# Scheduling of the sum-of-squares activations among the z-gate weight splits and v copies on the scalar engine, in the GDN projection block

A Trainium2 kernel in raw Bass, reviewed for correctness before it was run.

## The reference

~~~python
import jax, jax.numpy as jnp
from jax import lax
import numpy as np
D_MODEL = 1024
BATCH = 1
SEQ = 512
DEPTH = 2
N_A_LAYERS = DEPTH // 2
N_B_LAYERS = DEPTH - N_A_LAYERS
GDN_HEADS = 8
GDN_DK = 128
GDN_DV = 128
D_QK = GDN_HEADS * GDN_DK
D_VA = GDN_HEADS * GDN_DV
GDN_CONV_CH = 2 * D_QK + D_VA
GDN_IN = 2 * D_QK + 2 * D_VA + 2 * GDN_HEADS
CONV_WIDTH = 4
CHUNK = 64
MLA_HEADS = 8
Q_LORA = 512
KV_LORA = 256
D_NOPE = 128
D_ROPE = 64
D_V = 128
ROPE_THETA = 10000.0
Q_BLOCK = 128
N_EXPERTS = 64
TOP_K = 8
N_GROUPS = 8
TOPK_GROUPS = 4
D_EXPERT = 256
D_SHARED = 256
ROUTED_SCALE = 2.5
EXPERT_BLOCK = 128
DN_ALPHA = (2 * DEPTH) ** 0.25
DN_BETA = (8 * DEPTH) ** -0.25
EPS = 1e-6
LN_EPS = 1e-5
F32 = jnp.float32
kernel_name = 'yoco_gdn_mla_moe_deepnorm'
def layer_norm(x, g, b):
    xf = x.astype(F32)
    mu = jnp.mean(xf, -1, keepdims=True)
    var = jnp.mean(jnp.square(xf - mu), -1, keepdims=True)
    return ((xf - mu) * lax.rsqrt(var + LN_EPS) * g + b).astype(x.dtype)
def rms_norm(x, w):
    xf = x.astype(F32)
    return (xf * lax.rsqrt(jnp.mean(xf * xf, -1, keepdims=True) + EPS) * w).astype(x.dtype)
def l2_norm(x):
    return x * lax.rsqrt(jnp.sum(x * x, -1, keepdims=True) + EPS)
def rope_tables(L):
    inv = 1.0 / (ROPE_THETA ** (jnp.arange(0, D_ROPE, 2, dtype=F32) / D_ROPE))
    ang = jnp.arange(L, dtype=F32)[:, None] * inv[None, :]
    return jnp.cos(ang), jnp.sin(ang)
def apply_rope(x, cos, sin):
    x1, x2 = jnp.split(x.astype(F32), 2, axis=-1)
    return jnp.concatenate([x1 * cos - x2 * sin, x2 * cos + x1 * sin], -1).astype(x.dtype)
def causal_dwconv_silu(x, w):
    C = x.shape[-1]
    y = lax.conv_general_dilated(x, w[:, None, :].astype(x.dtype), window_strides=(1,),
                                 padding=[(CONV_WIDTH - 1, 0)],
                                 dimension_numbers=('NWC', 'WIO', 'NWC'),
                                 feature_group_count=C)
    return jax.nn.silu(y)
def chunk_gated_delta_rule(q, k, v, g, beta):
    B, L, H, DK = q.shape
    DV = v.shape[-1]
    N = L // CHUNK
    def chunks(t):
        t = t.reshape((B, N, CHUNK, H) + t.shape[3:])
        return jnp.moveaxis(t, (1, 3), (0, 2))
    q, k, v, g, beta = (chunks(t) for t in (q, k, v, g, beta))
    g = jnp.cumsum(g, axis=-1)
    pos = jnp.arange(CHUNK)
    incl = pos[:, None] >= pos[None, :]
    strict = pos[:, None] > pos[None, :]
    decay = jnp.exp(jnp.where(incl, g[..., :, None] - g[..., None, :], -jnp.inf))
    kb = k * beta[..., None]
    lower = jnp.where(strict, jnp.einsum('nbhid,nbhjd->nbhij', kb, k) * decay, 0.0)
    rhs = jnp.concatenate([v * beta[..., None], kb * jnp.exp(g)[..., None]], -1)
    sol = lax.linalg.triangular_solve(jnp.eye(CHUNK, dtype=F32) + lower, rhs,
                                      left_side=True, lower=True, unit_diagonal=True)
    u, w = sol[..., :DV], sol[..., DV:]
    attn = jnp.einsum('nbhid,nbhjd->nbhij', q, k) * decay
    def step(S, inp):
        qc, kc, uc, wc, gc, ac = inp
        v_new = uc - jnp.einsum('bhck,bhkv->bhcv', wc, S)
        o = (jnp.einsum('bhck,bhkv->bhcv', qc * jnp.exp(gc)[..., None], S)
             + jnp.einsum('bhij,bhjv->bhiv', ac, v_new))
        g_last = gc[..., -1:]
        S = (S * jnp.exp(g_last)[..., None]
             + jnp.einsum('bhck,bhcv->bhkv', kc * jnp.exp(g_last - gc)[..., None], v_new))
        return S, o
    S0 = jnp.zeros((B, H, DK, DV), F32)
    _, o = lax.scan(step, S0, (q, k, u, w, g, attn))
    return jnp.moveaxis(o, (0, 2), (1, 3)).reshape(B, L, H, DV)
def gated_deltanet(x, w_in, conv_w, A_log, dt_bias, onorm_w, w_out):
    B, L, _ = x.shape
    H = GDN_HEADS
    proj = x @ w_in
    qkv, z, a, b = jnp.split(proj, [GDN_CONV_CH, GDN_CONV_CH + D_VA, GDN_CONV_CH + D_VA + H], axis=-1)
    qkv = causal_dwconv_silu(qkv, conv_w)
    q, k, v = jnp.split(qkv, [D_QK, 2 * D_QK], axis=-1)
    q = l2_norm(q.reshape(B, L, H, GDN_DK).astype(F32)) * (GDN_DK ** -0.5)
    k = l2_norm(k.reshape(B, L, H, GDN_DK).astype(F32))
    v = v.reshape(B, L, H, GDN_DV).astype(F32)
    beta = jax.nn.sigmoid(b.astype(F32))
    g = -jnp.exp(A_log.astype(F32)) * jax.nn.softplus(a.astype(F32) + dt_bias.astype(F32))
    o = chunk_gated_delta_rule(q, k, v, g, beta)
    o = rms_norm(o, onorm_w) * jax.nn.silu(z.reshape(B, L, H, GDN_DV).astype(F32))
    return o.reshape(B, L, D_VA).astype(x.dtype) @ w_out
def shared_mla_kv(h, w_dkv, kv_norm_w, w_ukv, cos, sin):
    B, L, _ = h.shape
    ckv = h @ w_dkv
    c = rms_norm(ckv[..., :KV_LORA], kv_norm_w)
    k_rope = apply_rope(ckv[..., KV_LORA:], cos, sin)
    kv = (c @ w_ukv).reshape(B, L, MLA_HEADS, D_NOPE + D_V)
    return kv[..., :D_NOPE], k_rope, kv[..., D_NOPE:]
def mla_attention(x, w_dq, qnorm_w, w_uq, w_o, k_nope, k_rope, v, cos, sin):
    B, L, _ = x.shape
    q = (rms_norm(x @ w_dq, qnorm_w) @ w_uq).reshape(B, L, MLA_HEADS, D_NOPE + D_ROPE)
    q_nope = q[..., :D_NOPE]
    q_rope = apply_rope(q[..., D_NOPE:], cos[:, None], sin[:, None])
    nb = L // Q_BLOCK
    scale = (D_NOPE + D_ROPE) ** -0.5
    kpos = jnp.arange(L)
    def blocks(t):
        return jnp.moveaxis(t.reshape((B, nb, Q_BLOCK) + t.shape[2:]), 1, 0)
    def attend(args):
        qn, qr, i = args
        s = (jnp.einsum('bqhd,bkhd->bhqk', qn, k_nope)
             + jnp.einsum('bqhd,bkd->bhqk', qr, k_rope)).astype(F32) * scale
        qpos = i * Q_BLOCK + jnp.arange(Q_BLOCK)
        s = jnp.where(kpos[None, :] <= qpos[:, None], s, -jnp.inf)
        p = jax.nn.softmax(s, axis=-1).astype(v.dtype)
        return jnp.einsum('bhqk,bkhd->bqhd', p, v)
    o = lax.map(attend, (blocks(q_nope), blocks(q_rope), jnp.arange(nb)))
    return jnp.moveaxis(o, 0, 1).reshape(B, L, MLA_HEADS * D_V) @ w_o
def swiglu(x, wg, wu, wd):
    return (jax.nn.silu(x @ wg) * (x @ wu)) @ wd
def route(xf, w_router, bias):
    T = xf.shape[0]
    scores = jax.nn.sigmoid((xf @ w_router).astype(F32))
    biased = scores + bias.astype(F32)
    grouped = biased.reshape(T, N_GROUPS, N_EXPERTS // N_GROUPS)
    group_score = lax.top_k(grouped, 2)[0].sum(-1)
    _, top_groups = lax.top_k(group_score, TOPK_GROUPS)
    group_mask = jax.nn.one_hot(top_groups, N_GROUPS, dtype=F32).sum(1) > 0
    expert_mask = jnp.repeat(group_mask, N_EXPERTS // N_GROUPS, axis=-1)
    _, idx = lax.top_k(jnp.where(expert_mask, biased, -jnp.inf), TOP_K)
    w = jnp.take_along_axis(scores, idx, axis=-1)
    w = w / (w.sum(-1, keepdims=True) + 1e-20) * ROUTED_SCALE
    return idx, w
def routed_experts(xf, idx, w, w_gate, w_up, w_down):
    T, D = xf.shape
    A = T * TOP_K
    n_blocks = -(-A // EXPERT_BLOCK) + N_EXPERTS
    flat_e = idx.reshape(A)
    order = jnp.argsort(flat_e)
    e_sorted = flat_e[order]
    counts = jnp.bincount(flat_e, length=N_EXPERTS)
    padded = (counts + EXPERT_BLOCK - 1) // EXPERT_BLOCK * EXPERT_BLOCK
    pad_end = jnp.cumsum(padded)
    pad_start = pad_end - padded
    start = jnp.cumsum(counts) - counts
    dest = pad_start[e_sorted] + jnp.arange(A) - start[e_sorted]
    slot_tok = jnp.full((n_blocks * EXPERT_BLOCK,), T, jnp.int32).at[dest].set((order // TOP_K).astype(jnp.int32))
    slot_w = jnp.zeros((n_blocks * EXPERT_BLOCK,), F32).at[dest].set(w.reshape(A)[order])
    block_e = jnp.minimum(jnp.searchsorted(pad_end, jnp.arange(n_blocks) * EXPERT_BLOCK, side='right'),
                          N_EXPERTS - 1)
    x_pad = jnp.concatenate([xf, jnp.zeros((1, D), xf.dtype)], axis=0)
    def step(acc, inp):
        tok, wt, e = inp
        y = swiglu(x_pad[tok], w_gate[e], w_up[e], w_down[e]).astype(F32) * wt[:, None]
        return acc.at[tok].add(y), None
    acc, _ = lax.scan(step, jnp.zeros((T + 1, D), F32),
                      (slot_tok.reshape(n_blocks, EXPERT_BLOCK), slot_w.reshape(n_blocks, EXPERT_BLOCK), block_e))
    return acc[:T]
def moe_ffn(x, w_router, router_bias, w_gate, w_up, w_down, ws_gate, ws_up, ws_down):
    B, L, D = x.shape
    xf = x.reshape(B * L, D)
    idx, w = route(xf, w_router, router_bias)
    y = routed_experts(xf, idx, w, w_gate, w_up, w_down) + swiglu(xf, ws_gate, ws_up, ws_down).astype(F32)
    return y.astype(x.dtype).reshape(B, L, D)
def setup_inputs(seed: int = 0) -> dict:
    key = jax.random.key(seed)
    keys = iter(jax.random.split(key, 40))
    D = D_MODEL
    NA, NB = N_A_LAYERS, N_B_LAYERS
    def nrm(shape, scale):
        return jax.random.normal(next(keys), shape, F32) * scale
    def gain(shape):
        return 1.0 + nrm(shape, 0.02)
    a_col_scale = jnp.concatenate([jnp.ones((2 * D_QK,), F32), jnp.full((D_VA,), DN_BETA, F32),
                                   jnp.ones((D_VA + 2 * GDN_HEADS,), F32)])
    dt = jnp.exp(jax.random.uniform(next(keys), (NA, GDN_HEADS), F32,
                                    minval=float(np.log(1e-3)), maxval=float(np.log(1e-1))))
    ukv_col_scale = jnp.tile(jnp.concatenate([jnp.ones((D_NOPE,), F32), jnp.full((D_V,), DN_BETA, F32)]), MLA_HEADS)
    return {
        'x': jax.random.normal(next(keys), (BATCH, SEQ, D), F32),
        'a_w_in': nrm((NA, D, GDN_IN), D ** -0.5) * a_col_scale,
        'a_conv_w': nrm((NA, CONV_WIDTH, GDN_CONV_CH), CONV_WIDTH ** -0.5),
        'a_A_log': jnp.log(jax.random.uniform(next(keys), (NA, GDN_HEADS), F32, minval=1.0, maxval=16.0)),
        'a_dt_bias': dt + jnp.log(-jnp.expm1(-dt)),
        'a_onorm_w': gain((NA, GDN_DV)),
        'a_w_out': nrm((NA, D_VA, D), D_VA ** -0.5 * DN_BETA),
        'b_w_dq': nrm((NB, D, Q_LORA), D ** -0.5),
        'b_qnorm_w': gain((NB, Q_LORA)),
        'b_w_uq': nrm((NB, Q_LORA, MLA_HEADS * (D_NOPE + D_ROPE)), Q_LORA ** -0.5),
        'b_w_o': nrm((NB, MLA_HEADS * D_V, D), (MLA_HEADS * D_V) ** -0.5 * DN_BETA),
        'kv_w_dkv': nrm((D, KV_LORA + D_ROPE), D ** -0.5),
        'kv_norm_w': gain((KV_LORA,)),
        'kv_w_ukv': nrm((KV_LORA, MLA_HEADS * (D_NOPE + D_V)), KV_LORA ** -0.5) * ukv_col_scale,
        'ln1_g': gain((DEPTH, D)),
        'ln1_b': nrm((DEPTH, D), 0.02),
        'ln2_g': gain((DEPTH, D)),
        'ln2_b': nrm((DEPTH, D), 0.02),
        'moe_w_router': nrm((DEPTH, D, N_EXPERTS), D ** -0.5),
        'moe_router_bias': nrm((DEPTH, N_EXPERTS), 0.01),
        'moe_w_gate': nrm((DEPTH, N_EXPERTS, D, D_EXPERT), D ** -0.5),
        'moe_w_up': nrm((DEPTH, N_EXPERTS, D, D_EXPERT), D ** -0.5),
        'moe_w_down': nrm((DEPTH, N_EXPERTS, D_EXPERT, D), D_EXPERT ** -0.5 * DN_BETA),
        'moe_ws_gate': nrm((DEPTH, D, D_SHARED), D ** -0.5),
        'moe_ws_up': nrm((DEPTH, D, D_SHARED), D ** -0.5),
        'moe_ws_down': nrm((DEPTH, D_SHARED, D), D_SHARED ** -0.5 * DN_BETA),
    }
def reference(x, a_w_in, a_conv_w, a_A_log, a_dt_bias, a_onorm_w, a_w_out,
              b_w_dq, b_qnorm_w, b_w_uq, b_w_o, kv_w_dkv, kv_norm_w, kv_w_ukv,
              ln1_g, ln1_b, ln2_g, ln2_b, moe_w_router, moe_router_bias,
              moe_w_gate, moe_w_up, moe_w_down, moe_ws_gate, moe_ws_up, moe_ws_down):
    L = x.shape[1]
    cos, sin = rope_tables(L)
    h = x
    k_nope = k_rope = v = None
    for layer in range(DEPTH):
        if layer < N_A_LAYERS:
            i = layer
            mix = gated_deltanet(h, a_w_in[i], a_conv_w[i], a_A_log[i], a_dt_bias[i], a_onorm_w[i], a_w_out[i])
        else:
            i = layer - N_A_LAYERS
            mix = mla_attention(h, b_w_dq[i], b_qnorm_w[i], b_w_uq[i], b_w_o[i], k_nope, k_rope, v, cos, sin)
        h = layer_norm(DN_ALPHA * h + mix, ln1_g[layer], ln1_b[layer])
        ffn = moe_ffn(h, moe_w_router[layer], moe_router_bias[layer], moe_w_gate[layer], moe_w_up[layer],
                      moe_w_down[layer], moe_ws_gate[layer], moe_ws_up[layer], moe_ws_down[layer])
        h = layer_norm(DN_ALPHA * h + ffn, ln2_g[layer], ln2_b[layer])
        if layer == N_A_LAYERS - 1:
            k_nope, k_rope, v = shared_mla_kv(h, kv_w_dkv, kv_norm_w, kv_w_ukv, cos, sin)
    return h
_drawn_inputs = setup_inputs
def setup_inputs(seed=0):
    import zlib
    import numpy as np
    out = dict(_drawn_inputs(seed))
    spreads = {}
    factors = {'b_qnorm_w': 8.0, 'kv_norm_w': 8.0}
    for name, (base, spread) in spreads.items():
        noise = np.random.default_rng([zlib.crc32(name.encode()), seed]).standard_normal(out[name].shape)
        drawn = base * np.exp(spread * noise) if base else spread * noise
        out[name] = __import__('jax').numpy.asarray(drawn.astype(out[name].dtype))
    for name, factor in factors.items():
        out[name] = (out[name] * factor).astype(out[name].dtype)
    return out
~~~

## The kernel before

This version passed the check below.

Parts that the change does not touch are left out, as marked.

~~~python
from contextlib import ExitStack
import numpy as np
import concourse.bass as bass
from concourse import mybir
F32 = mybir.dt.float32
F32R = mybir.dt.float32r
U32 = mybir.dt.uint32
I32 = mybir.dt.int32
ALU = mybir.AluOpType
ACT = mybir.ActivationFunctionType
AX = mybir.AxisListType
P = 128
T = 512
TT = T // P
D = 1024
KD = D // P
H = 8
HG = 4
CHUNK = 128
CHUNKS = P // CHUNK
CONV = 4
N_QKV = 3 * H
Q_LORA = 512
KQ = Q_LORA // P
KV_LORA = 256
KC = KV_LORA // P
D_ROPE = 64
RH = D_ROPE // 2
QH = P + D_ROPE
E = 64
GROUPS = 8
PER = E // GROUPS
TOP_GROUPS = 4
FE = 256
RING = 6
SLOTS_IN_RING = 12
EXPERT_SLOTS = ((0, 1, 2), (6, 7, 8), (3, 4, 5), (9, 10, 11))
UNIT = 2048
HALF = UNIT // 2
LOADED = 32
CAP = P
ROWS_MOVED = (64, 80, P)
SLOTS = CAP // 2
CH_GU = 4
CH = 1024
ROUTED_SCALE = 2.5
ALPHA = 4 ** 0.25
EPS = 1e-6
LN_EPS = 1e-5
NEG = -3.0e38
LEVELS = 7
ATT_SCALE = QH ** -0.5
(C_ID, C_CUM, C_INCL, C_AFTER, C_ONES, C_CAUSAL, C_TOK, C_LOW, C_M0, C_MT) = range(10)
N_CONST = C_MT + LEVELS
# ... lines 55 to 80 left out
def build(nc, a, out):
    ctx = ExitStack()
    with ctx:
        def sb(name, shape, dt=F32, scope=ctx):
            return scope.enter_context(nc.sbuf_tensor(name, shape, dt))
        def sem(name):
            return Count(ctx.enter_context(nc.semaphore(name)))
        def sb_both(name, shape, scope=ctx):
            with nc.sbuf_tensor(name + "_r", shape, F32R) as as_f32r:
                pass
            return sb(name, shape, scope=scope), as_f32r
        bank = [ctx.enter_context(nc.psum_tensor(f"bank{i}", [P, 512], F32)) for i in range(8)]
        h_rows = nc.dram_tensor("h_rows", (T, D + E), F32).ap()
        moe_sum = nc.dram_tensor("moe_sum", (T, D), F32).ap()
        gain_row = nc.dram_tensor("gain_row", (2, TT, H, P), F32).ap()
# ... lines 96 to 160 left out
        for j in range(4):
            add_unit(rows_pk(a["a_w_in"][0], 3072 + 256 * j, 256), 256, qkv_w_lo, 2 * N_QKV + KD * (j // 2 + 1), next_slot())
        UNIT_OUT, UNIT_ROUTER, UNIT_SHARED, UNIT_EXPERT = [0, 0], [0, 0], [0, 0], [0, 0]
        def tail_units(layer, w_out):
# ... lines 165 to 189 left out
        UNIT_DKV = len(units)
        DKV = (KV_LORA + D_ROPE) // 2
        for j in range(2):
            add_unit(rows_pk(a["kv_w_dkv"], DKV * j, DKV), DKV, ckv_ready, TT, next_slot())
        UNIT_DQ = len(units)
        for j in range(2):
            add_unit(rows_pk(a["b_w_dq"][0], 256 * j, 256), 256, cq_ready, TT * (j + 1), next_slot())
        UNIT_UKV = len(units)
        for j in range(2):
            add_unit(rows_kp(a["kv_w_ukv"], 1024 * j, 1024), 1024, ukv_ready, 8 * (j + 1), next_slot())
        UNIT_UQ = len(units)
# ... lines 201 to 267 left out
                n = 2 * tt + half
                act.wait_ge(hT_ready.sem, hT_ready.base + n + 1)
                nc.scalar.copy(hT[:, half * 4:half * 4 + 4, tt * P:(tt + 1) * P], heads(bank[6 + half][:, :])).then_inc(hT_copied.sem, 1)
        def act_store_rows(act, tt):
            link(act, "act", nc.scalar.copy(y_rows[:, tt, :].rearrange("p (k q) -> p k q", k=KD), resid[:, tt, :].rearrange("p (q k) -> p k q", k=KD)))
            act.dma_start(h_rows[tt * P:(tt + 1) * P, 0:D], y_rows[:, tt, :]).then_inc(rows_stored.sem, 16)
        def pe_router(pe, layer, tt):
            if tt == 0:
                unit_wait(pe, UNIT_ROUTER[layer])
            w = unit_flat(UNIT_ROUTER[layer], KD * E).rearrange("p (k e) -> p k e", e=E)
            for k in range(KD):
                if k % 4 == 0:
                    pe.wait_ge(hT_copied.sem, hT_copied.base + 2 * tt + k // 4 + 1)
                last = nc.tensor.matmul(bank[2][:, tt * E:(tt + 1) * E], lhsT=hT[:, k, tt * P:(tt + 1) * P], rhs=w[:, k, :], start=k == 0, stop=k == KD - 1)
            if tt == TT - 1:
                last.then_inc(router_ready.sem, 1)
        def resid_block(tt, k):
            return resid[:, tt, :].rearrange("p (q k) -> p k q", k=KD)[:, k, :]
        ln_done = sem("ln_done")
        shift_done = sem("shift_done")
        trT_copied = sem("trT_copied")
        var_ready = sem("var_ready")
        std_ready = sem("std_ready")
        def dve_layer_norm(v, tt, stats, gain, bias):
            s = stats[:, tt, :]
            for half in range(2):
                last = nc.vector.bn_stats(s[:, 6 * half:6 * half + 6], resid[:, tt, half * 512:(half + 1) * 512])
            link(v, "dve", last)
            nc.vector.bn_aggr(s[:, 12:14], s[:, 0:12]).then_inc(var_ready.sem, 1)
            v.wait_ge(std_ready.sem, std_ready.base + tt + 1)
            link(v, "dve", nc.vector.reciprocal(s[:, 14:15], s[:, 14:15]))
            r = resid[:, tt, :]
            link(v, "dve", nc.vector.scalar_tensor_tensor(out=r, in0=r, scalar=s[:, 12:13], in1=gain[:, :], op0=ALU.subtract, op1=ALU.mult))
            nc.vector.scalar_tensor_tensor(out=r, in0=r, scalar=s[:, 14:15], in1=bias[:, :], op0=ALU.mult, op1=ALU.add).then_inc(ln_done.sem, 1)
        def act_layer_norm(act, tt, stats):
            act.wait_ge(var_ready.sem, var_ready.base + tt + 1)
            nc.scalar.activation(stats[:, tt, 14:15], stats[:, tt, 13:14], ACT.Sqrt, bias=eps_col[:, 1:2]).then_inc(std_ready.sem, 1)
        gdn = ExitStack()
        qkT, qkT_r = sb_both("qkT", [P, 2 * H, T], scope=gdn)
        v_tok = sb("v_tok", [P, TT, H, P], scope=gdn)
        z_gate = ring[:, 6:8, :].rearrange("p a (b d) -> p (a b) d", d=D)
        g_tok = sb("g_tok", [P, TT, H], scope=gdn)
        beta = sb("beta", [P, TT, H], scope=gdn)
        k_gain = sb("k_gain", [P, TT, H], scope=gdn)
        k_norm = sb("k_norm", [P, TT, H], scope=gdn)
        q_gain = sb("q_gain", [P, TT, H], scope=gdn)
        q_gain2 = sb("q_gain2", [P, TT, H], scope=gdn)
        o_rms = sb("o_rms", [P, TT, H], scope=gdn)
        onorm = sb("onorm", [P, 1], scope=gdn)
        proj = ExitStack()
        w_ab = sb("w_ab", [P, KD, 2 * H], scope=proj)
        conv_rows = sb("conv_rows", [CONV * N_QKV, P], scope=proj)
        conv_w = sb("conv_w", [P, CONV, N_QKV], scope=proj)
        a_log = sb("a_log", [P, H], scope=proj)
        dt_bias = sb("dt_bias", [P, H], scope=proj)
        conv_out = sb("conv_out", [P, 2, T], scope=proj)
        conv_act = sb("conv_act", [P, 2, T], scope=proj)
        squares = conv_out
        hT_h = sb("hT_h", [P, KD, T], F32R, scope=proj)
        hT_l = sb("hT_l", [P, KD, T], F32R, scope=proj)
        qkv_h = sb("qkv_h", [P, 2, KD // 2, P], F32R, scope=proj)
        qkv_l = sb("qkv_l", [P, 2, KD // 2, P], F32R, scope=proj)
        gate_in = sb("gate_in", [P, TT, H], scope=proj)
        gate_abs = sb("gate_abs", [P, TT, H], scope=proj)
        one_row = sb("one_row", [P, 2 * H - 1 + P], scope=proj)
        sums = sb("sums", [P, T], scope=proj)
        sum_cols = sb("sum_cols", [P, TT, 2 * H], scope=proj)
        x_in = [sem(f"x_in{i}") for i in range(TT)]
        const_in = sem("const_in")
        convw_ready = sem("convw_ready")
        ab_ready = sem("ab_ready")
        ab_act = sem("ab_act")
        ab_dve = sem("ab_dve")
        conv_done = sem("conv_done")
        hT_hi = sem("hT_hi")
        first_half_used = sem("first_half_used")
        silu_done = sem("silu_done")
        squared = sem("squared")
        side_ready = sem("side_ready")
        sums_ready = sem("sums_ready")
        sums_copied = sem("sums_copied")
        eps_set = sem("eps_set")
        v_copied = sem("v_copied")
        z_done = sem("z_done")
        z_used = sem("z_used")
        SMALL_0 = 16 * 4
        qkv_bank = (bank[4], bank[5], bank[0])
        def qkv_cols(c, part):
            u, half = divmod(c, 2)
            return unit_cols(u)[:, 4 * part:4 * part + 4, half * P:(half + 1) * P]
        def act_qkv_hi(act, c, parts):
            for part in parts:
                if c % 2 == 0 and part == 0:
                    unit_wait(act, c // 2)
                if c >= 1 and part == 0:
                    act.wait_ge(first_half_used.sem, first_half_used.base + c)
                elif c >= 1:
                    act.wait_ge(qkv_ready.sem, qkv_ready.base + c)
                nc.scalar.copy(qkv_h[:, part, :, :], qkv_cols(c, part)).then_inc(qkv_w_hi.sem, 1)
        def dve_qkv_lo(v, c, parts):
            for part in parts:
                v.wait_ge(qkv_w_hi.sem, qkv_w_hi.base + 2 * c + part + 1)
                nc.vector.tensor_tensor(qkv_l[:, part, :, :], qkv_cols(c, part), qkv_h[:, part, :, :].bitcast(F32), ALU.subtract).then_inc(qkv_w_lo.sem, 1)
        def z_cols(n):
            half, k = divmod(n, KD)
            slot = slot_of(12 + 2 * half)
            return ring[:, slot:slot + 2, k * 256:(k + 1) * 256]
        z_first = ring_r[:, 8, :].rearrange("p (n c) -> p n c", c=512)
        def z_parts(n):
            if n < 2:
                return z_first[:, 2 * n, :], z_first[:, 2 * n + 1, :]
            return [w[:, n % 2, :, :].rearrange("p a b -> p (a b)") for w in (qkv_h, qkv_l)]
        def two_halves(ap):
            return ap.rearrange("p (u b) -> p u b", u=2)
        def z_bank(half, tt):
            return bank[(1, 2, 3, 4, 5, 0, 7, 1)[TT * half + tt]]
        def act_z_hi(act, n):
            half, k = divmod(n, KD)
            if k == 0:
                unit_wait(act, 12 + 2 * half)
                unit_wait(act, 13 + 2 * half)
            if n < 2:
                pass
            elif n < 4:
                used = first_half_used if n == 2 else qkv_ready
                act.wait_ge(used.sem, used.base + N_QKV)
            elif (n - 2) % KD == KD - 1:
                act.wait_ge(z_ready.sem, z_ready.base + TT * ((n - 2) // KD + 1))
            else:
                act.wait_ge(z_used.sem, z_used.base + (n - 2) // KD * (KD - 1) + (n - 2) % KD + 1)
            nc.scalar.copy(two_halves(z_parts(n)[0]), z_cols(n)).then_inc(qkv_w_hi.sem, 1)
        def dve_z_lo(v, n):
            v.wait_ge(qkv_w_hi.sem, qkv_w_hi.base + 2 * N_QKV + n + 1)
            high, low = z_parts(n)
            nc.vector.tensor_tensor(two_halves(low), z_cols(n), two_halves(high).bitcast(F32), ALU.subtract).then_inc(qkv_w_lo.sem, 1)
        with nc.Block(name="gdn_projections") as block:
            @block.sync
            def _(sp):
                sp.dma_start(const[:, :, :], a["const"].rearrange("p (n q) -> p n q", q=P)).then_inc(const_in.sem, 16)
                for tt in range(TT):
                    sp.dma_start(resid[:, tt, :], a["x"][0, tt * P:(tt + 1) * P, :]).then_inc(x_in[tt].sem, 16)
                load_units(sp, 0, 16 + RING)
                nxt[0] = 16 + RING
            @block.scalar
            def _(act):
                act.dma_start(w_ab[:, :, :], rows_pk(a["a_w_in"][0], 4096, 2 * H)).then_inc(small_in.sem, 16)
                act.dma_start(conv_rows[:, :], a["a_conv_w"][0].rearrange("j (c p) -> (j c) p", p=P)).then_inc(small_in.sem, 16)
                act.dma_start(a_log[:, :], a["a_A_log"][0].partition_broadcast(P)).then_inc(small_in.sem, 16)
                act.dma_start(dt_bias[:, :], a["a_dt_bias"][0].partition_broadcast(P)).then_inc(small_in.sem, 16)
                for n in range(2 * TT):
                    tt, half = divmod(n, 2)
                    act.wait_ge(tr_ready.sem, tr_ready.base + n + 1)
                    k, tok = slice(4 * half, 4 * half + 4), slice(tt * P, (tt + 1) * P)
                    nc.scalar.copy(hT[:, k, tok], heads(bank[n % 2][:, :]))
                    nc.scalar.copy(hT_h[:, k, tok], heads(bank[n % 2][:, :])).then_inc(hT_hi.sem, 1)
                act_qkv_hi(act, 0, range(2))
                act.wait_ge(small_in.sem, small_in.base + SMALL_0)
                nc.scalar.activation(a_log[:, :], a_log[:, :], ACT.Exp).then_inc(ab_act.sem, 1)
                act.wait_ge(ab_ready.sem, ab_ready.base + 1)
                nc.scalar.activation(beta[:, :, :], bank[2][:, 0:TT * 16].rearrange("p (t c) -> p t c", c=16)[:, :, H:16],
                                         ACT.Exp, scale=-1.0).then_inc(ab_act.sem, 1)
                act.wait_ge(ab_dve.sem, ab_dve.base + 1)
                link(act, "act", nc.scalar.activation(gate_abs[:, :, :], gate_in[:, :, :], ACT.Abs))
                link(act, "act", nc.scalar.activation(gate_abs[:, :, :], gate_abs[:, :, :], ACT.Exp, scale=-1.0))
                nc.scalar.activation(gate_abs[:, :, :], gate_abs[:, :, :], ACT.Ln, bias=1.0).then_inc(ab_act.sem, 1)
                def copy_v(h):
                    act.wait_ge(side_ready.sem, side_ready.base + h + 1)
                    nc.scalar.copy(v_tok[:, :, h, :], heads(bank[6 + h % 2][:, :])).then_inc(v_copied.sem, 1)
                act.wait_ge(eps_set.sem, eps_set.base + 2)
                act_qkv_hi(act, 1, [0])
                for c in range(N_QKV):
                    if c + 1 < N_QKV:
                        act_qkv_hi(act, c + 1, [1])
                    if c + 2 < N_QKV:
                        act_qkv_hi(act, c + 2, [0])
                    elif c + 2 == N_QKV:
                        act_z_hi(act, 0)
                        act_z_hi(act, 1)
                    act.wait_ge(conv_done.sem, conv_done.base + c + 1)
                    if c >= 2 * H + 2:
                        act.wait_ge(side_ready.sem, side_ready.base + c - 2 * H - 1)
                    dst = qkT[:, c, :] if c < 2 * H else conv_act[:, c % 2, :]
                    nc.scalar.activation(dst, conv_out[:, c % 2, :], ACT.Silu).then_inc(silu_done.sem, 1)
                    if c >= 2 * H + 2:
                        copy_v(c - 2 - 2 * H)
                act_z_hi(act, 2)
                copy_v(H - 2)
                act_z_hi(act, 3)
                copy_v(H - 1)
                for n in range(4, 2 * KD):
                    for c in range(2 * n - 6 if n > 4 else 0, min(2 * n - 4, 2 * H)):
                        if c >= 2:
                            act.wait_ge(sums_ready.sem, sums_ready.base + c - 1)
                        nc.scalar.activation(squares[:, c % 2, :], qkT[:, c, :], ACT.Square).then_inc(squared.sem, 1)
                    act_z_hi(act, n)
                act.wait_ge(sums_copied.sem, sums_copied.base + 2)
                nc.scalar.activation(k_norm[:, :, :], sum_cols[:, :, H:], ACT.Sqrt)
                act.wait_ge(sums_copied.sem, sums_copied.base + 3)
                nc.scalar.activation(q_gain[:, :, :], q_gain2[:, :, :], ACT.Sqrt, scale=float(P))
            @block.tensor
            def _(pe):
                pe.wait_ge(const_in.sem, const_in.base + 16)
                pe_transpose_tokens(pe, resid_block, lambda tt, half: pe.wait_ge(x_in[tt].sem, x_in[tt].base + 16))
                pe.wait_ge(small_in.sem, small_in.base + SMALL_0)
                nc.tensor.transpose(bank[3][:, 0:CONV * N_QKV], conv_rows[:, :], const[0:CONV * N_QKV, C_ID, 0:CONV * N_QKV]).then_inc(convw_ready.sem, 1)
                pe.wait_ge(tr_copied.sem, tr_copied.base + 2 * TT)
                for tt in range(TT):
                    for k in range(KD):
                        last = nc.tensor.matmul(bank[2][:, tt * 16:(tt + 1) * 16], lhsT=hT[:, k, tt * P:(tt + 1) * P], rhs=w_ab[:, k, :],
                                                start=k == 0, stop=k == KD - 1)
                last.then_inc(ab_ready.sem, 1)
                def transpose_v(h):
                    c = 2 * H + h
                    pe.wait_ge(silu_done.sem, silu_done.base + c + 1)
                    if h >= 2:
                        pe.wait_ge(v_copied.sem, v_copied.base + h - 1)
                    for tt in range(TT):
                        last = nc.tensor.transpose(bank[6 + h % 2][:, tt * P:(tt + 1) * P], conv_act[:, c % 2, tt * P:(tt + 1) * P], ident)
                    last.then_inc(side_ready.sem, 1)
                def sum_squares(c):
                    pe.wait_ge(squared.sem, squared.base + c + 1)
                    if c == 0:
                        pe.wait_ge(v_copied.sem, v_copied.base + H)
                    nc.tensor.matmul(bank[6][:, :], lhsT=one_row[:, 2 * H - 1 - c:2 * H - 1 - c + P], rhs=squares[:, c % 2, :], start=c == 0, stop=c == 2 * H - 1).then_inc(sums_ready.sem, 1)
                def transpose_sums():
                    pe.wait_ge(sums_copied.sem, sums_copied.base + 1)
                    for tt in range(TT):
                        last = nc.tensor.transpose(bank[6][:, tt * P:(tt + 1) * P], sums[:, tt * P:(tt + 1) * P], ident)
                    last.then_inc(sums_ready.sem, 1)
                for c in range(N_QKV):
                    if c >= 3:
                        pe.wait_ge(conv_done.sem, conv_done.base + c - 2)
                    out = qkv_bank[c % 3][:, :]
                    for part in range(2):
                        pe.wait_ge(qkv_w_lo.sem, qkv_w_lo.base + 2 * c + part + 1)
                        for j in range(4):
                            k = 4 * part + j
                            nc.tensor.matmul(out, lhsT=qkv_l[:, part, j, :], rhs=hT_h[:, k, :], start=k == 0, stop=False)
                            nc.tensor.matmul(out, lhsT=qkv_h[:, part, j, :], rhs=hT_l[:, k, :], start=False, stop=False)
                            last = nc.tensor.matmul(out, lhsT=qkv_h[:, part, j, :], rhs=hT_h[:, k, :], start=False, stop=k == KD - 1)
                        last.then_inc(qkv_ready.sem if part else first_half_used.sem, 1)
                    if c > 2 * H:
                        transpose_v(c - 1 - 2 * H)
                for n in range(2 * KD):
                    half, k = divmod(n, KD)
                    pe.wait_ge(qkv_w_lo.sem, qkv_w_lo.base + 2 * N_QKV + n + 1)
                    for tt in range(TT):
                        if k == 0 and half == 0 and tt == TT - 1:
                            pe.wait_ge(conv_done.sem, conv_done.base + N_QKV - 2)
                        elif k == 0 and half == 1:
                            if tt < 2:
                                pe.wait_ge(conv_done.sem, conv_done.base + N_QKV - 1 + tt)
                            elif tt == TT - 1:
                                pe.wait_ge(z_done.sem, z_done.base + 1)
                        out, tok = z_bank(half, tt)[:, :], slice(tt * P, (tt + 1) * P)
                        wh, wl = z_parts(n)
                        nc.tensor.matmul(out, lhsT=hT_l[:, k, tok], rhs=wh, start=k == 0, stop=False)
                        nc.tensor.matmul(out, lhsT=hT_h[:, k, tok], rhs=wl, start=False, stop=False)
                        last = nc.tensor.matmul(out, lhsT=hT_h[:, k, tok], rhs=wh, start=False, stop=k == KD - 1)
                        if k == KD - 1:
                            last.then_inc(z_ready.sem, 1)
                        elif tt == TT - 1:
                            last.then_inc(z_used.sem, 1)
                    if n == 0:
                        transpose_v(H - 1)
                        pe.wait_ge(eps_set.sem, eps_set.base + 4)
                    if n < H:
                        sum_squares(2 * n)
                        sum_squares(2 * n + 1)
                    elif n == H + 1:
                        transpose_sums()
            @block.vector
            def _(v):
                for n in range(2 * TT):
                    tt, half = divmod(n, 2)
                    v.wait_ge(hT_hi.sem, hT_hi.base + n + 1)
                    k, tok = slice(4 * half, 4 * half + 4), slice(tt * P, (tt + 1) * P)
                    nc.vector.tensor_tensor(hT_l[:, k, tok], heads(bank[n % 2][:, :]), hT_h[:, k, tok].bitcast(F32), ALU.subtract).then_inc(tr_copied.sem, 1)
                dve_qkv_lo(v, 0, range(2))
                v.wait_ge(convw_ready.sem, convw_ready.base + 1)
                link(v, "dve", nc.vector.tensor_copy(conv_w[:, :, :], bank[3][:, 0:CONV * N_QKV].rearrange("p (j c) -> p j c", c=N_QKV)))
                v.wait_ge(ab_ready.sem, ab_ready.base + 1)
                ab = bank[2][:, 0:TT * 16].rearrange("p (t c) -> p t c", c=16)
                v.wait_ge(ab_act.sem, ab_act.base + 2)
                nc.vector.tensor_tensor(gate_in[:, :, :], ab[:, :, 0:H], dt_bias[:, :].unsqueeze(1).to_broadcast([P, TT, H]), ALU.add).then_inc(ab_dve.sem, 1)
                link(v, "dve", nc.vector.tensor_single_scalar(beta[:, :, :], beta[:, :, :], 1.0, ALU.add))
                link(v, "dve", nc.vector.reciprocal(beta[:, :, :], beta[:, :, :]))
                v.wait_ge(ab_act.sem, ab_act.base + 3)
                link(v, "dve", nc.vector.scalar_tensor_tensor(out=gate_in[:, :, :], in0=gate_in[:, :, :], scalar=0.0, in1=gate_abs[:, :, :], op0=ALU.max, op1=ALU.add))
                link(v, "dve", nc.vector.scalar_tensor_tensor(out=g_tok[:, :, :], in0=gate_in[:, :, :], scalar=-1.0, in1=a_log[:, :].unsqueeze(1).to_broadcast([P, TT, H]), op0=ALU.mult, op1=ALU.mult))
                def copy_z(half):
                    for tt in range(TT):
                        v.wait_ge(z_ready.sem, z_ready.base + TT * half + tt + 1)
                        nc.vector.tensor_copy(z_gate[:, tt, half * 512:(half + 1) * 512], z_bank(half, tt)[:, :]).then_inc(z_done.sem, 1)
                def copy_sums():
                    v.wait_ge(sums_ready.sem, sums_ready.base + 2 * H)
                    nc.vector.tensor_copy(sums[:, :], bank[6][:, :]).then_inc(sums_copied.sem, 1)
                def norms():
                    v.wait_ge(sums_ready.sem, sums_ready.base + 2 * H + 1)
                    nc.vector.tensor_scalar(sum_cols[:, :, :], heads(bank[6][:, :])[:, :, 0:2 * H], 1.0, EPS, ALU.mult, ALU.add).then_inc(sums_copied.sem, 1)
                    v.wait_ge(sums_copied.sem, sums_copied.base + 2)
                    link(v, "dve", nc.vector.reciprocal(q_gain2[:, :, :], sum_cols[:, :, 0:H]))
                    nc.vector.tensor_single_scalar(q_gain2[:, :, :], q_gain2[:, :, :], 1.0 / (P * P), ALU.mult).then_inc(sums_copied.sem, 1)
                    link(v, "dve", nc.vector.reciprocal(k_gain[:, :, :], sum_cols[:, :, H:]))
                    nc.vector.tensor_tensor(k_gain[:, :, :], k_gain[:, :, :], beta[:, :, :], ALU.mult)
                dve_qkv_lo(v, 1, [0])
                for c in range(N_QKV):
                    if c + 1 < N_QKV:
                        dve_qkv_lo(v, c + 1, [1])
                    v.wait_ge(qkv_ready.sem, qkv_ready.base + c + 1)
                    if c >= 2:
                        v.wait_ge(silu_done.sem, silu_done.base + c - 1)
                    x, y = qkv_bank[c % 3], conv_out[:, c % 2, :]
                    link(v, "dve", nc.vector.tensor_scalar(y, x[:, :], conv_w[:, CONV - 1, c:c + 1], None, ALU.mult))
                    for back in range(1, CONV):
                        if back == CONV - 1 and c + 2 < N_QKV:
                            dve_qkv_lo(v, c + 2, [0])
                        elif back == CONV - 1:
                            dve_z_lo(v, c + 2 - N_QKV)
                        w = conv_w[:, CONV - 1 - back, c:c + 1]
                        ins = nc.vector.scalar_tensor_tensor(out=y[:, back:T], in0=x[:, 0:T - back], scalar=w, in1=y[:, back:T], op0=ALU.mult, op1=ALU.add)
                        if back < CONV - 1:
                            link(v, "dve", ins)
                    ins.then_inc(conv_done.sem, 1)
                for n in range(2, 2 * KD):
                    dve_z_lo(v, n)
                    if n == KD + 1:
                        copy_z(0)
                        copy_sums()
                    elif n == KD + 3:
                        norms()
                copy_z(1)
            @block.gpsimd
            def _(pool):
                nc.gpsimd.memset(eps_col[:, 0:1], EPS).then_inc(eps_set.sem, 1)
                nc.gpsimd.memset(eps_col[:, 1:2], LN_EPS).then_inc(eps_set.sem, 1)
                nc.gpsimd.memset(one_row[:, :], 0.0).then_inc(eps_set.sem, 1)
                pool.wait_ge(eps_set.sem, eps_set.base + 3)
                nc.gpsimd.memset(one_row[:, 2 * H - 1:2 * H], 1.0).then_inc(eps_set.sem, 1)
        proj.close()
        core = ExitStack()
        def pair(name):
            return [sb(f"{name}{g}", [P, HG, P], scope=core) for g in range(2)]
        def spare(j):
            return [heads(hT[:, j + g, :]) for g in range(2)]
        sym, upper, diag, sdec = spare(0), spare(2), spare(4), spare(6)
        X, Y, prod_vnew, keg_wT, k_dec, state, eg_row = (pair(n) for n in ("X", "Y", "prod_vnew", "keg_wT", "k_dec", "state", "eg_row"))
        attnT, S = ([pair(f"{n}{b}_") for b in range(2)] for n in ("attnT", "S"))
        masked = [pair(f"masked{b}_") for b in range(2)]
        gcol = sb("gcol", [P, TT, H], scope=core)
        ecol = sb("ecol", [P, 2, TT, H], scope=core)
        eg_last = sb("eg_last", [P, 2, 2, HG, CHUNKS], scope=core)
        core_sems = {n: sem(n) for n in (
            "cols_ready", "cols_exp", "cols_copied", "rows_ready", "arg_done", "sym_done", "upper_done", "kq_ready", "kq_done", "b_ready", "w_scaled", "diag_done",
            "xy_done", "mask_done", "prod_ready", "prod_copied", "y_ready", "y_copied", "xy_ready", "ktok_ready", "k_scaled", "v_scaled", "q_decayed",
            "uw_ready", "uw_copied", "ws_ready", "vnew_done", "scan_ready", "state_decayed", "state_done", "o_copied")}
        (cols_ready, cols_exp, cols_copied, rows_ready, arg_done, sym_done, upper_done, kq_ready, kq_done, b_ready, w_scaled, diag_done,
         xy_done, mask_done, prod_ready, prod_copied, y_ready, y_copied, xy_ready, ktok_ready, k_scaled, v_scaled, q_decayed,
         uw_ready, uw_copied, ws_ready, vnew_done, scan_ready, state_decayed, state_done, o_copied) = core_sems.values()
        NS = 2 * TT
        LV = LEVELS - 1
        gated_ready, onorm_in = sem("gated_ready"), sem("onorm_in")
        rms_in, rms_out, gate_open, gated_hi = after(silu_done, N_QKV), after(side_ready, H), after(squared, 2 * H), after(conv_done, N_QKV)
        def dve_rms_gain(v, tiles):
            link(v, "dve", nc.vector.reciprocal(o_rms[:, tiles, :], o_rms[:, tiles, :]))
            link(v, "dve", nc.vector.tensor_tensor(o_rms[:, tiles, :], o_rms[:, tiles, :], q_gain[:, tiles, :], ALU.mult))
        def dve_rms(v, tt):
            o = v_tok[:, tt, :, :]
            link(v, "dve", nc.vector.tensor_tensor(o, o, o_rms[:, tt, :].unsqueeze(2).to_broadcast([P, H, P]), ALU.mult))
        def dve_gate(v, tt):
            o = v_tok[:, tt, :, :]
            v.wait_ge(gate_open.sem, gate_open.base + tt + 1)
            nc.vector.tensor_tensor(o, o, heads(z_gate[:, tt, :]), ALU.mult).then_inc(gated_ready.sem, 1)
        qk_of = qkT[:, :, :].rearrange("p (a h) t -> p a h t", a=2)
        def ev(s, c):
            tt, g = divmod(s, 2)
            return 2 * CHUNKS * tt + 2 * c + g
        def hv(s, half):
            tt, g = divmod(s, 2)
# ... lines 647 to 663 left out
        row_made, row_copied, row_stored = after(convw_ready, 1), after(ab_ready, 1), after(const_in, 16)
        gate_row_in, gain_row_in = [after(first_half_used, N_QKV), after(v_copied, H)], [after(hT_hi, 2 * TT), after(sums_ready, 2 * H + 1)]
        with nc.Block(name="gdn_delta_rule") as block:
            @block.sync
# ... lines 668 to 685 left out
            def _(pe):
# ... lines 687 to 702 left out
                def keys_queries(s, half):
# ... lines 704 to 710 left out
                    for j in range(2):
                        h = HG * g + 2 * half + j
                        last = nc.tensor.matmul(kq_bank(s, half)[:, 2 * j * P:2 * (j + 1) * P], lhsT=qkT[:, H + h, tok], rhs=qk_of[:, :, h, tok], start=True, stop=True)
                    last.then_inc(kq_ready.sem, 1)
                def gain_rows(s):
# ... lines 716 to 722 left out
                def keys_T(s):
                    tt, g, tok, b = tile(s)
                    for h in range(HG):
                        last = nc.tensor.transpose(b[0][:, h * P:(h + 1) * P], qkT[:, H + HG * g + h, tok], ident)
                    last.then_inc(ktok_ready.sem, 1)
                def product(s, level):
# ... lines 729 to 762 left out
                def from_state(s, c):
                    tt, g, tok, b = tile(s)
                    R, C = slice(c * CHUNK, (c + 1) * CHUNK), slice(tt * P + c * CHUNK, tt * P + (c + 1) * CHUNK)
# ... lines 766 to 779 left out
                    for h in range(HG):
                        nc.tensor.matmul(b[3][R, h * P:(h + 1) * P], lhsT=qkT[:, HG * g + h, C], rhs=state[g][:, h, :], start=h == 0, stop=False)
                def from_values(s, c):
                    tt, g, tok, b = tile(s)
                    R = slice(c * CHUNK, (c + 1) * CHUNK)
# ... lines 785 to 820 left out
            def _(act):
# ... lines 822 to 842 left out
                for tt in range(TT):
# ... lines 844 to 863 left out
                    for c in range(CHUNKS):
                        R = slice(c * CHUNK, (c + 1) * CHUNK)
# ... lines 866 to 872 left out
            def _(v):
# ... lines 874 to 932 left out
                for tt in range(TT):
# ... lines 934 to 963 left out
                    for c in range(CHUNKS):
                        R = slice(c * CHUNK, (c + 1) * CHUNK)
# ... lines 966 to 982 left out
            def _(pool):
# ... lines 984 to 1007 left out
                def decay_queries(s):
                    tt, g, tok, b = tile(s)
                    hs = slice(HG * g, HG * g + HG)
                    nc.gpsimd.tensor_tensor(qkT[:, hs, tok], qkT[:, hs, tok], eg_row[g][:, :, :], ALU.mult).then_inc(q_decayed.sem, 1)
                for g in range(2):
                    nc.gpsimd.memset(state[g][:, :, :], 0.0).then_inc(state_decayed.sem, 1)
# ... lines 1014 to 1223 left out
        LOOP = (E - 8) // 4
        def moe(layer):
# ... lines 1226 to 1272 left out
            U = UNIT_EXPERT[layer]
            US = UNIT_SHARED[layer]
# ... lines 1275 to 1518 left out
            def dve_route(v, while_tokens_turn):
                L = lambda ins: link(v, "dve", ins)
# ... lines 1521 to 1525 left out
                tt_(pairs_hi[:, :, :], b8[:, :, 0:4], b8[:, :, 4:8], ALU.max)
                L(tt_(pairs_lo[:, :, :], b8[:, :, 0:4], b8[:, :, 4:8], ALU.min))
                tt_(four_hi[:, :, :], pairs_hi[:, :, 0:2], pairs_hi[:, :, 2:4], ALU.max)
                tt_(four_lo[:, :, :], pairs_hi[:, :, 0:2], pairs_hi[:, :, 2:4], ALU.min)
                L(tt_(four_tmp[:, :, :], pairs_lo[:, :, 0:2], pairs_lo[:, :, 2:4], ALU.max))
                L(tt_(four_lo[:, :, :], four_lo[:, :, :], four_tmp[:, :, :], ALU.max))
                gs = group_score[:, :, :].rearrange("p t g -> p (t g)").unsqueeze(2)
                gt = group_tmp[:, :, :].rearrange("p t g -> p (t g)").unsqueeze(2)
                tt_(gs, four_hi[:, :, 0:1], four_hi[:, :, 1:2], ALU.max)
                tt_(gt, four_hi[:, :, 0:1], four_hi[:, :, 1:2], ALU.min)
                L(tt_(four_tmp[:, :, 0:1], four_lo[:, :, 0:1], four_lo[:, :, 1:2], ALU.max))
                L(tt_(gt, gt, four_tmp[:, :, 0:1], ALU.max))
# ... lines 1538 to 1568 left out
            def dve_counts(v):
                L = lambda ins: link(v, "dve", ins)
# ... lines 1571 to 1651 left out
            OVER_SLOTS = (6, 7, 10)
# ... lines 1653 to 2024 left out
        NA = TT * H
# ... lines 2026 to 2312 left out
def kernel(**inputs):
# ... lines 2314 to 2319 left out
    a = {name: nc.dram_tensor(f"in_{name}", v.shape, mybir.dt.from_np(v.dtype), kind="ExternalInput").ap() for name, v in arrays.items()}
    out = nc.dram_tensor("out", (1, T, D), F32, kind="ExternalOutput").ap()
# ... lines 2322 to 2325 left out
~~~

## The change

The scalar engine squares each of the 16 q and k channel blocks so that the tensor engine can sum them for the l2 norms. The change issues these squares in pairs through a helper, `square_pair(n)`, and starts them two steps earlier, right after the v copies `copy_v(H - 2)` and `copy_v(H - 1)`. Each pair is then ready when the tensor engine reaches `sum_squares(2 * n)` in its z loop. The first pair is ordered behind the last two Silu reads of the shared `conv_out` buffer by a wait on `silu_done`.

~~~diff
--- before.py
+++ after.py
@@ -449,17 +449,24 @@
                     dst = qkT[:, c, :] if c < 2 * H else conv_act[:, c % 2, :]
                     nc.scalar.activation(dst, conv_out[:, c % 2, :], ACT.Silu).then_inc(silu_done.sem, 1)
                     if c >= 2 * H + 2:
                         copy_v(c - 2 - 2 * H)
+                def square_pair(n):
+                    for c in (2 * n, 2 * n + 1):
+                        if c >= 2:
+                            act.wait_ge(sums_ready.sem, sums_ready.base + c - 1)
+                        else:
+                            act.wait_ge(silu_done.sem, silu_done.base + N_QKV - 1 + c)
+                        nc.scalar.activation(squares[:, c % 2, :], qkT[:, c, :], ACT.Square).then_inc(squared.sem, 1)
                 act_z_hi(act, 2)
                 copy_v(H - 2)
+                square_pair(0)
                 act_z_hi(act, 3)
                 copy_v(H - 1)
+                square_pair(1)
                 for n in range(4, 2 * KD):
-                    for c in range(2 * n - 6 if n > 4 else 0, min(2 * n - 4, 2 * H)):
-                        if c >= 2:
-                            act.wait_ge(sums_ready.sem, sums_ready.base + c - 1)
-                        nc.scalar.activation(squares[:, c % 2, :], qkT[:, c, :], ACT.Square).then_inc(squared.sem, 1)
+                    if n - 2 < H:
+                        square_pair(n - 2)
                     act_z_hi(act, n)
                 act.wait_ge(sums_copied.sem, sums_copied.base + 2)
                 nc.scalar.activation(k_norm[:, :, :], sum_cols[:, :, H:], ACT.Sqrt)
                 act.wait_ge(sums_copied.sem, sums_copied.base + 3)
~~~

## The check

The check is the build for the chip, then a run in the instruction-level simulator with its race detector on. The run must end, and the outputs must be finite and agree with the reference within bounds. The ways it can end:

A. it passes
B. a data race: two accesses to the same memory (SBUF, PSUM or DRAM) that nothing orders, a PSUM bank conflict among them
C. a semaphore race: a wait that different increments can meet, or an increment or clear that is not ordered with a wait and can change what the wait sees
D. deadlock or hang: instructions wait on each other for ever, whether the build finds the cycle, the simulator stops, or the run times out
E. NaN or inf turns up in an output or on the way
F. wrong values: finite, but they differ from the reference by more than the check allows
G. a read of memory that was never written or still holds another tile's data, or an access out of bounds
H. the build refuses the kernel: no space, an operand or instruction that the hardware rules do not allow, or a check of the builder such as low-precision accumulation
I. the chip stops the program with an error

## The review, before the run

**Shared buffer `squares = conv_out`.** This is the main risk, because the squares now start before `copy_v(H - 1)`. In the old order that copy's wait on `side_ready` implied that all 24 Silu activations were done. `squares[:, 0, :]` was last read by the Silu of c=22, and `squares[:, 1, :]` by the Silu of c=23.

The new branch `act.wait_ge(silu_done.sem, silu_done.base + N_QKV - 1 + c)` waits for 23 at c=0 and 24 at c=1. These are exactly the counts that those two reads post. VectorE's writes into the same bytes are ordered by `act.wait_ge(conv_done.sem, conv_done.base + c + 1)`, which ScalarE passes up to 24 before the last Silu. No other engine reads `conv_out` at this point, since v goes through `conv_act`.

**Reuse of the two halves.** For c>=2 the wait is `sums_ready` at c-1, so `sum_squares(c-2)` has finished reading that half. `sums_ready` comes from PE in program order, 16 from the sums and a 17th from the transpose. The largest value this helper waits for is 14.

**Reads of `qkT[:, c, :]`.** ScalarE wrote them in the Silu loop. The wait for 23 covers block 0. The wait for 24 covers all later blocks.

**Coverage.** Pairs 0 and 1 are explicit. In the loop, n=4..9 gives pairs 2..7 through `if n - 2 < H`. That is c=0..15 once each, in order, so `squared` ends at 16. This matches PE's waits for c+1 and the later base `after(squared, 2 * H)`.

**Deadlock, start of the z loop.**
- PE at n=0 needs `qkv_w_lo` 49, which follows from `act_z_hi(0)` inside the Silu loop. It then runs `transpose_v(7)`, which needs `silu_done` 24 and `v_copied` 6.
- `sum_squares(0)` needs `squared` 1 and `v_copied` 8.
- ScalarE reaches `copy_v(7)` after `square_pair(0)` and `act_z_hi(3)`. Neither waits on `sums_ready`, and `act_z_hi(3)` waits only for `qkv_ready` 24. There is no cycle.
- `square_pair(1)`, which does wait on `sums_ready` 1 and 2, comes after `copy_v(7)`. Putting it before that copy would have hung.

**Deadlock, steady state.**
- `square_pair(m)` needs sums up to 2m-1, posted in PE iteration m-1. That iteration needs the z split m-1, which ScalarE issued earlier.
- At n=4, pair 2 needs `sums_ready` 3 and 4 from PE n=1. Then `act_z_hi(4)` needs `z_used` 3 from PE n=2, which needs only squares up to c=3 and split 2.
- At n=8, pair 6 needs `sums_ready` 12 from PE n=5. `act_z_hi(8)` needs `z_used` 7 from PE n=6.
- At n=9, pair 7 needs `sums_ready` 14 from PE n=6. `act_z_hi(9)` needs `z_ready` 4 from PE n=7, which issues those matmuls before `sum_squares(14)`.
- VectorE `copy_z(0)` and `copy_sums()` follow `dve_z_lo(9)`. Pair 7 precedes `act_z_hi(9)`, so `sums_ready` 16 arrives. PE n=8 waits for `z_done` 1, which this path supplies. `transpose_sums()` at n=9 then gets `sums_copied` 1.

**PSUM.** `sum_squares` accumulates in bank 6. The first write still waits for `v_copied` 8, after the reads by `copy_v(6)`. The z groups use banks 1, 2, 3, 4 and then 5, 0, 7, 1, so no start flag touches bank 6 during the sum. The squares read and write only SBUF.

**Semaphore races.** Within the block ScalarE alone raises `silu_done` and `squared`, and PE alone raises `sums_ready`. No wait can be met by increments from two engines.

**Build, shapes and numerics.** Operands and function are the same as before, with no new buffer. The helper's closure names are all defined. Each sum adds the same values in the same order of c.

**Least trust.** The `silu_done` wait before the first pair, because it replaces an ordering that used to come through PE. Its numbers are exact.

Chances: A 0.95, B 0.02, C 0.005, D 0.015, E 0.002, F 0.004, G 0.002, H 0.001, I 0.001.

Forecast: A

## The result

The version passed the check. It also gave the right result on a Trainium2 chip.

## An earlier try

An earlier version of this change failed with a data race:

~~~text
RaceCondition: Single-core race (core 0)
WRITE(conv_out) without proper synchronization with prior op READ(conv_out) which is Activation instruction #104, but this WRITE is only synchronized with Activation instructions through #103.
Prior Instruction I-330 : ACT Activation wait:S[side_ready]>=6 out=[dt.float32@conv_act_set+512:[[1024, 128], [1, 512]]] in=[dt.float32@conv_out_set+512:[[1024, 128], [1, 512]], 0, 1, 0] func=ActivationFunctionType.Silu  update:S[silu_done]++1
Current Instruction I-338 : ACT Activation out=[dt.float32@conv_out_set+512:[[1024, 128], [1, 512]]] in=[dt.float32@qkT_set+512:[[8192, 128], [1, 512]], 0, 1, 0] func=ActivationFunctionType.Square  update:S[squared]++1
~~~

From that version to this one:

~~~diff
--- before.py
+++ after.py
@@ -448,18 +448,20 @@
                         act.wait_ge(side_ready.sem, side_ready.base + c - 2 * H - 1)
                     dst = qkT[:, c, :] if c < 2 * H else conv_act[:, c % 2, :]
                     nc.scalar.activation(dst, conv_out[:, c % 2, :], ACT.Silu).then_inc(silu_done.sem, 1)
                     if c >= 2 * H + 2:
                         copy_v(c - 2 - 2 * H)
                 def square_pair(n):
                     for c in (2 * n, 2 * n + 1):
                         if c >= 2:
                             act.wait_ge(sums_ready.sem, sums_ready.base + c - 1)
+                        else:
+                            act.wait_ge(silu_done.sem, silu_done.base + N_QKV - 1 + c)
                         nc.scalar.activation(squares[:, c % 2, :], qkT[:, c, :], ACT.Square).then_inc(squared.sem, 1)
                 act_z_hi(act, 2)
                 copy_v(H - 2)
                 square_pair(0)
                 act_z_hi(act, 3)
                 copy_v(H - 1)
                 square_pair(1)
                 for n in range(4, 2 * KD):
                     if n - 2 < H:
~~~

## Why

**The `conv_out` reuse.** `squares = conv_out`, so a Square overwrites a half that a Silu reads. `squares[:, 0, :]` is last read by the Silu of c=22, and `squares[:, 1, :]` by the Silu of c=23. Each Silu posts one `silu_done`, so those reads are the 23rd and 24th. The new line waits for exactly these:

`act.wait_ge(silu_done.sem, silu_done.base + N_QKV - 1 + c)`

gives 23 at c=0 and 24 at c=1.

**What the earlier try shows.** The line-by-line difference is only the `else` branch with that wait, so the added branch is what cures the reported race. The report can be placed by counting.
- The prior Silu waits for `side_ready` 6 and reads half 1 (`conv_out_set+512`). The loop waits for `c - 2 * H - 1`, so with a base of 0 this is c=23.
- The Square that collides reads `qkT_set+512`, which is block c=1.

**Why c=0 was not reported.** `copy_v(H - 2)` stands before `square_pair(0)` and waits for `side_ready` 7. PE posts that after `transpose_v(6)`, which waits for `silu_done` 23 and `v_copied` 5. So the Silu of c=22 was already known to be finished, but the Silu of c=23 was not. Only `transpose_v(7)`, through `copy_v(H - 1)`, would have shown `silu_done` 24, and that copy now comes after the pair. The wait at c=0 is therefore redundant by the code, and the wait at c=1 is the necessary one.

Program order on ScalarE alone did not satisfy the race detector. A constant wait for 23 on both trips would leave the same gap at c=1 (not run).

**Later reuse of the two halves.** For c>=2, `act.wait_ge(sums_ready.sem, sums_ready.base + c - 1)` means `sum_squares(c - 2)` has read the half. PE posts `sums_ready` in order of c. A wait one lower would let a Square overwrite a half that PE may still be reading (not run).

**Counts.** Pairs 0 and 1 are explicit, and `if n - 2 < H` gives pairs 2 to 7 at n=4 to 9. That is 16 Squares, once each and in order. It matches PE's waits and the later base `after(squared, 2 * H)`.

**No cycle.** In ScalarE order come `square_pair(0)`, `act_z_hi(3)`, `copy_v(H - 1)`, `square_pair(1)`. The first three wait for nothing that `sum_squares` posts. PE's `sum_squares(0)` waits for `v_copied` at H, which `copy_v(H - 1)` supplies, and then posts the first count that `square_pair(1)` needs; `sum_squares(1)` posts the second.

If `square_pair(1)` stood before `copy_v(H - 1)`, ScalarE would wait at the pair for `sums_ready` 1. PE would wait in `sum_squares(0)` for a copy that lies behind that pair, and both would stop (not run).

In the loop, pair m waits for sums that PE posts at trip m-1, and what those need from ScalarE (pairs up to m-1, splits up to m-1 and the v copies) it has already issued.

**What moved.** Pair 0 and pairs 2 to 7 each run one z split earlier. Pair 1 keeps its place before `act_z_hi(4)`.

**Not settled.** No run times the change. No run shows the earlier try on a chip, so whether its race would corrupt a value there is open. No run has only one of the two new waits.

## On a chip

This version was also run on a Trainium2 chip and gave the right result, so little is left open for it apart from its speed, which no result shown measures. Whether the earlier try's write after read on ScalarE would go wrong on silicon is not shown: the Trainium skill's "VectorE: DVE Perf Modes" page reports stale same-engine reads after writes, including a ScalarE accumulator output used as the next op's scale, but not this direction.

## The review in hindsight

The review forecast A and was right. The deciding step was seeing that "the squares now start before `copy_v(H - 1)`", whose `side_ready` wait had implied all 24 Silu activations, and then matching 23 and 24 in the new wait against the last reader of each half. The earlier try's race lies exactly where the review put its least trust.

One refinement was missed. The review treats both new waits as replacing the ordering that came through PE. `copy_v(H - 2)` still precedes the pair, and its `side_ready` 7 already implies `silu_done` 23. So only the c=1 wait restores a lost edge. Following `transpose_v(6)` back to its wait on `silu_done` shows this. It does not affect the forecast.

The intent's phrase "starts them two steps earlier" is also loose. By the loop indices most pairs move by one split and pair 1 does not move.

## What to carry to other kernels

When work is moved earlier past a wait, list what that wait implied indirectly through other engines, and check each buffer the moved work reads or writes against it, half by half. In the earlier try the remaining wait covered one half of the shared buffer and missed the other by a single count. In that try the race detector wanted an ordering edge although the reader and the later writer sit on the same engine, so program order was no answer to it.
